# A change to a kernel

A Trainium2 kernel in raw Bass. Each change is traced through the code before it is run; then its result is given, and at the end why.

## The inputs

From the reference program:

~~~python
D_MODEL = 2048
BATCH = 1
SEQ = 256
DEPTH = 2
N_A_LAYERS = DEPTH // 2
N_B_LAYERS = DEPTH - N_A_LAYERS
MEM_LEN = 256
MEM_HEADS = 4
MEM_HEAD_DIM = 128
MEM_WIDTH = MEM_HEADS * MEM_HEAD_DIM
MIX_WIDTH = D_MODEL
POOL_WIDTH = MIX_WIDTH - MEM_WIDTH
POOL_WINDOWS = (2, 4, 8, 16)
N_POOL_GROUPS = len(POOL_WINDOWS)
POOL_GROUP = POOL_WIDTH // N_POOL_GROUPS
DIFF_HEAD_DIM = 64
DIFF_V_DIM = 2 * DIFF_HEAD_DIM
DIFF_HEADS = POOL_WIDTH // DIFF_V_DIM
DIFF_QK_WIDTH = DIFF_HEADS * DIFF_HEAD_DIM
DIFF_V_WIDTH = DIFF_HEADS * DIFF_V_DIM
KV_WIDTH = 2 * DIFF_QK_WIDTH + DIFF_V_WIDTH
ROPE_THETA = 500000.0
ROPE_DIM = DIFF_HEAD_DIM // 4
D_FF = 4 * D_MODEL
Q_BLOCK = 128
EPS = 1e-6
NEG_INF = -1e30
DEPTH_2 = 1
LRU_WIDTH = D_MODEL
LRU_BLOCKS = 16
LRU_BLOCK_DIM = LRU_WIDTH // LRU_BLOCKS
LRU_C = 8.0
CONV_WIDTH = 4
CONV_LEFT = 2
N_HEADS = 16
N_KV_HEADS = 4
HEAD_DIM = 128
GROUP = N_HEADS // N_KV_HEADS
ATTN_WIDTH = N_HEADS * HEAD_DIM
KV_WIDTH_2 = N_KV_HEADS * HEAD_DIM
def setup_inputs(seed=0):
    out = dict(first_inputs(seed))
    for name, value in second_inputs(seed + 1).items():
        if name != "x":
            out[name + "_2"] = value
    return out
def setup_inputs(seed=0):
    import zlib
    import numpy as np
    out = dict(_drawn_inputs(seed))
    spreads = {}
    factors = {'mix_norm': 5.922,
     'mem_norm': 8.0,
     'mem_q_norm': 8.0,
     'mem_k_norm': 8.0,
     'ffn_norm': 3.266,
     'kv_norm': 6.663,
     'k_norm': 8.0,
     'q_norm': 8.0,
     'subln_norm': 63.282,
     'norm_pre_w_2': 10.231,
     'conv_b_2': 16.898,
     'lru_b_r_2': 64.0,
     'lru_b_i_2': 64.0,
     'attn_sink_2': 200.0,
     'norm_post_w_2': 106.059}
    for name, (base, spread) in spreads.items():
        noise = np.random.default_rng([zlib.crc32(name.encode()), seed]).standard_normal(out[name].shape)
        drawn = base * np.exp(spread * noise) if base else spread * noise
        out[name] = __import__('jax').numpy.asarray(drawn.astype(out[name].dtype))
    for name, factor in factors.items():
        out[name] = (out[name] * factor).astype(out[name].dtype)
    return out
~~~

## The kernel

This version passes the check below. Parts that the changes do not touch are left out, as marked.

~~~python
import itertools
import math
from contextlib import ExitStack
import numpy as np
import concourse.bass as bass
from concourse import mybir
P = 128
TOK = 256
TB = TOK // P
D = 2048
NK = D // P
GW = 512
SLAB_K = 2
# ... lines 14 to 24 left out
DH, DK, DV = 12, 64, 128
# ... lines 26 to 53 left out
def at(n):
    assert n > 0
    return n
# ... lines 57 to 67 left out
class Part:
    def __init__(self, pair, stage, j, v):
        self.pair, self.stage, self.j, self.v = pair, stage, j, v
        self.n = None
class Pair:
    def __init__(self, layer, chunk, src, col, first):
        self.layer, self.chunk, self.src, self.col, self.first = layer, chunk, src, col, first
# ... lines 75 to 77 left out
    def end(self, stage):
        return self.parts[stage, QUARTERS - 1].v
class Schedule:
    def __init__(self):
# ... lines 82 to 86 left out
        self.tails = 0
        self.turns = 0
        self.staged = 0
# ... lines 90 to 93 left out
        self.pairs = []
        self.stream = []
    def pair_of(self, layer, chunk, src, col, first, last):
        p = len(self.pairs)
        pair = Pair(layer, chunk, src, col, not any(q.layer == layer for q in self.pairs))
        self.pairs.append(pair)
        parts = list(itertools.product(STAGES, range(QUARTERS)))
        for i, (stage, j) in enumerate(parts):
            v = first + i * (last - first) // (len(parts) - 1)
            part = Part(p, stage, j, v)
            pair.parts[stage, j] = part
            self.parts.setdefault(v, []).append(part)
        return p
    def number_all(self):
        taken = [0] * RAW
        for v in range(NSLAB * len(self.groups)):
            for part in [None] + self.parts.get(v, []):
                t = Task(len(self.stream), v // NSLAB, v % NSLAB, part)
                if part is None:
                    of, _, _, _ = self.slab_of(t.g, t.s)
                    taken[t.slot] += SLAB_K if self.groups[of].pieces else 1
                else:
                    part.n = t.n
                    taken[t.slot] += part.stage != "p1"
# ... lines 118 to 125 left out
    def at(self, eng, slab, name, *args):
        self.steps[eng].setdefault(slab, []).append((name, args))
    def weave(self, a, b, first):
        order = [(a, k) for k in first[0]] + [(b, k) for k in first[0]]
        for part in first[1:]:
# ... lines 131 to 136 left out
    def end(self, g):
        return self.ends.get(g, NSLAB * (g + 1))
# ... lines 139 to 142 left out
    def epilogue(self, g, kind, *args, late=False):
        s = self.end(g)
        self.at("act", s + (2 if late else 1), "epi_" + kind, g, *args)
        self.at("dve", s + (3 if late else 1), "epi_" + kind, g, *args)
    def tail(self, slab_pe, slab_split, source, dst, kt, gain=None, lent=None):
# ... lines 148 to 155 left out
    def turned(self, slab_turn, slab_split, source, dst, kt, gain=None, room="u0"):
        t, n = self.tails, self.turns
        self.tails += 1
        self.turns += 1
        self.at("dve", slab_turn, "turn", t, source, room)
        self.at("pool", slab_turn, "shuffle", t, n, room)
        self.at("act", slab_split, "tail", t, dst, kt, gain, ("turned", n, room))
        self.at("dve", slab_split, "tail", t, dst, kt, gain, ("turned", n, room))
        return t
# ... lines 165 to 170 left out
    def grouped(self, j, p):
# ... lines 172 to 175 left out
        for name, off in (("smx", 4), ("prob", 5), ("turn", 5), ("o", 13), ("lo", 14)):
# ... lines 177 to 192 left out
    def pair(self, i, p, score, pt):
        for name, at in (("in", p), ("score", score), ("pt", pt)):
# ... lines 195 to 197 left out
        for name, at, a in (("smx", score + 3, 0), ("smx", score + 4, 1), ("prob", score + 5, 0),
                            ("prob", score + 6, 1)):
# ... lines 200 to 207 left out
        parts = {"q": ("sum", "root", "rope"), "k": ("sum", "root", "scale", "rope"), "mq": ("sum", "root")}
        n = self.norms
        self.norms += 1
        self.at("act", square, "norm_square", *what, n)
        for part, s in zip(parts.get(what[0], ("sum", "root", "scale")), slabs, strict=True):
            self.at("dve", s, "norm_" + part, *what, n)
MEMJ, MEM1J = 0, MH // 2
B2J = MEM1J + MH // 2
NJOB = B2J + H2 // 2
NPAIR = DH // 2
FF2_PAIR = ((0, 1, 2, 3, 4, 5), (6, 7))
FF2_LATE = ((0, 1, 2, 3), (4, 5), (6, 7))
FF2_EVEN = ((0, 1), (2, 3), (4, 5), (6, 7))
PAIRS = (0, 1, 1, 2)
STAGES = ("p1", "p2", "p5", "p3", "p6", "p7", "p4")
CHAIN = {"p1": 0, "p5": 1, "p6": 2, "p4": 3}
BLOCKS = {"p1": (0, 0), "p2": (1, 0), "p5": (0, 1), "p3": (1, 1), "p6": (1, 1), "p7": (0, 0), "p4": (1, 0)}
SUMS = {"p5": 0, "p7": 1, "p3": 2, "p6": 3}
QUARTERS = NK // 2 // SLAB_K
def plan():
    sc = Schedule()
    S = NSLAB
    g0 = sc.group("w_mem_kv0", 0, 0, 1)
    g1 = sc.group("w_mem_kv0", 0, GW, 1)
    for g, (a, b) in enumerate(((-1, -1), (-1, 0), (0, 2), (2, 4))):
        sc.tail(a, b, ("mem", g), 1, 4 * g, "mem0")
        sc.groups[g0].need[2 * g] = [("tail_lo", g + 1)]
    for i, s in enumerate((3, 5, 6, 7)):
        sc.at("act", s, "x_stat", 0, i)
    sc.at("dve", 8, "x_rstd", 0)
    sc.epilogue(g0, "memk")
    sc.epilogue(g1, "memv")
    for g, (a, b) in enumerate(((7, 9), (9, 11), (12, 14), (15, 17))):
        sc.tail(a, b, ("x0", g), 0, 4 * g, "mix0")
    for i, s in enumerate((10, 12, 13, 15)):
        sc.at("act", s, "x_stat", 1, i)
    sc.at("dve", 18, "x_rstd", 1)
    q = sc.group("w_in0", 0, POOLW, 0)
    sc.groups[q].need[0] = [("tail_lo", sc.tails - 1)]
    sc.groups[q].need[S - 2] = [("tail_lo", sc.tails)]
    sc.at("dve", S * q + 6, "lambda_sums")
    sc.at("act", S * q + 7, "lambda_exps")
    sc.at("dve", S * q + 8, "lambda_done")
    sc.at("dve", S * (q + 5) + 5, "rope_gains")
    sc.at("dve", S * (q + 6) + 7, "softplus", 0)
    sc.at("dve", S * (q + 7), "softplus", 1)
    us = [sc.group("w_in0", 0, GW * i, 0) for i in range(3)]
    sc.epilogue(q, "store", "u", 1, POOLW)
    for i, g in enumerate(us):
        sc.epilogue(g, "store", "u", 1, GW * i)
    sc.norm(("mk", 0, g0), S * g1 + 2, (S * g1 + 3, S * g1 + 4, S * g1 + 5))
    sc.at("pe", S * q + 3, "mk_tp", 0)
    sc.at("act", S * q + 5, "mk_t", 0)
    sc.norm(("mq", 0, q), S * us[0] + 2, (S * us[0] + 3, S * us[0] + 4))
    sc.attention(MEMJ, S * us[0] + 4)
    sc.attention(MEMJ + 1, S * us[1] + 4)
    out0 = us[2] + 1
    sc.info["x0_tail"] = sc.tails
    for i, p in enumerate((S * us[1] + 2, S * us[2] + 2, S * out0 + 2, S * out0 + 6)):
        need = us[(PG * (i + 1) - 1) // GW]
        sc.at("pool", 0, "pool_w", i)
        sc.at("pe", p, "pool_mix", i, need)
        sc.at("act", p + 3, "pool_mid", i)
        sc.at("pe", p + 2, "pool_mm", i)
        sc.at("act", p + 5, "pool_hi", i)
        sc.at("dve", p + 5, "pool_lo", i)
    def project_out(layer, src, dst, rst_ffn, need, woven):
        gs = [sc.group(f"w_out{layer}", 0, GW * i, src) for i in range(4)]
        sc.weave(gs[0], gs[1], woven)
        for n, wanted in need:
            sc.groups[gs[0] + n // S].need[n % S] = [wanted]
        for i, g in enumerate(gs):
            e = sc.end(g)
            sc.epilogue(g, "add", GW * i)
            sc.at("act", e + 2, "x_stat", rst_ffn, i, g)
            if i < 3:
                sc.turned(e + 2, e + (12 if i == 1 else 9), ("x", i, g), dst, 4 * i, f"ffn{layer}", room=f"u{i % 2}")
            else:
                sc.tail(e + 3, e + 5, ("x", i, g), dst, 4 * i, f"ffn{layer}")
        sc.at("dve", S * (gs[3] + 1) + 3, "x_rstd", rst_ffn)
    def seven(layer, chunk, src, col, first, last):
        p = sc.pair_of(layer, chunk, src, col, first, last)
        pair = sc.pairs[p]
        sc.at("act", pair.end("p1") + 3, "part_p1", p)
        sc.at("dve", pair.end("p2") + 3, "part_c11", p)
        sc.at("act", pair.end("p5") + 3, "part_p5", p)
# ... lines 294 to 307 stand in the diff
            gs = [sc.group(f"w_ff1{layer}", 0, D * c + GW * i, a) for i in range(2 * count, 4)]
            if c == 0:
                sc.fed_late(gs[0])
                v = S * gs[0]
                for n in range(4):
                    sc.at("dve", v + 8 + n, "sum_full", n, sc.tails)
                for n in range(5):
                    sc.at("dve", v + 12 + n, "sum", n)
                for n in range(4):
                    sc.at("act", v + (13, 14, 16, 17)[n], "sum_hi", layer, n)
                    sc.at("dve", v + (14, 15, 17, 18)[n], "sum_lo", layer, n)
# ... lines 319 to 325 stand in the diff
                late = 1 if count else 0
                sc.at("act", e + 1, "epi_relu2", g, rst, sc.staged, sc.tails)
                sc.at("act", e + 1 + late, "epi_square", g, sc.tails)
                sc.turned(e + 2 + late, e + 9 + late, ("staged", sc.staged), z, 4 * (2 * count + i))
                sc.staged += 1
            fs = [sc.group(f"w_ff2{layer}", D * c, GW * i, z) for i in range(4)]
            f = S * fs[0]
            sc.weave(fs[0], fs[1], FF2_PAIR if count < 2 else FF2_LATE)
            at_need = ((0, 2), (4, 1), (12, 0)) if count < 2 else ((0, 3), (2, 2), (8, 1), (12, 0))
            for n, left in at_need:
# ... lines 336 to 346 stand in the diff
                drain(q, "n1", rst, z, 12, f + 38, f + 44)
            for i, g in enumerate(fs):
                e = sc.end(g)
                sc.epilogue(g, "add", GW * i)
                if c < NCHUNK - 1:
                    continue
                sc.at("act", e + 2, "x_stat", next_rst, i, g)
                if i < 3:
                    sc.turned(e + 2, e + (12 if i == 1 else 9), ("x", i, g), a, 4 * i, next_gain, room=f"u{i % 2}")
                else:
                    sc.tail(e + 3, e + 5, ("x", i, g), a, 4 * i, next_gain)
        sc.at("dve", S * (fs[3] + 1) + 3, "x_rstd", next_rst)
    project_out(0, 1, 0, 2, need=[(0, ("att_lo", MEMJ + 2)), (4, ("pool_lo", 1)), (5, ("pool_lo", 2)),
                                  (10, ("pool_lo", 3)), (12, ("pool_lo", 4))],
                woven=((6, 7), (0, 1, 2), (3,), (4, 5)))
    ffn(0, 2, 0, 1, 3, None)
    def mixed(w, col, fold, pieces=None):
        return sc.group(w, 0, col, 0, pieces=pieces, fold=fold)
    k0 = mixed("w_kv", 0, "kv", True)
    w = S * k0
    q0 = mixed("w_in1", 0, "mix1", True)
    v0 = mixed("w_kv", 2 * QKW, "kv")
    mq = mixed("w_in1", POOLW, "mix1")
    m0 = sc.group("w_mem_kv1", 0, 0, 1)
    m1 = sc.group("w_mem_kv1", 0, GW, 1)
    k1 = mixed("w_kv", 256, "kv", True)
    q1 = mixed("w_in1", 256, "mix1", True)
    k2 = mixed("w_kv", 512, "kv", True)
    q2 = mixed("w_in1", 512, "mix1", True)
    v1 = mixed("w_kv", 2 * QKW + GW, "kv")
    v2 = mixed("w_kv", 2 * QKW + 2 * GW, "kv")
    sc.info.update(mem=(g0, m0), v=(v0, v1, v2), pv=(None, v1, None))
    sc.fed_late(k0)
    sc.info["head_tail"] = sc.tails
    for i in range(4):
        sc.at("pool", w + (0, 1, 7, 15)[i], "mem_again", i, sc.tails)
        sc.turned(w + 6 + 8 * i, w + 14 + 8 * i, ("mem1", i), 1, 4 * i, "mem1", room="values")
        sc.groups[m0].need[2 * i] = [("tail_lo", sc.tails)]
    for i, (kg, qg, vg) in enumerate(((k0, q0, v0), (k1, q1, v1), (k2, q2, v2))):
        sc.epilogue(kg, "store2", "kv", 3, 256 * i)
        sc.epilogue(qg, "store2", "u", 3, 256 * i)
        sc.epilogue(vg, "store", "kv", 3, 2 * QKW + GW * i)
    sc.epilogue(mq, "store", "u", 3, POOLW)
    sc.epilogue(m0, "memk")
    sc.epilogue(m1, "memv")
    def slabs(*a):
        return [w + i for i in a]
    sc.norm(("k", 0, k0), w + 9, slabs(10, 11, 12, 13))
    sc.norm(("q", 0, q0), w + 17, slabs(18, 19, 20))
    sc.pair(0, w + 21, w + 22, w + 28)
    sc.pair(1, w + 28, w + 30, w + 36)
    sc.norm(("mq", 1, mq), w + 33, slabs(38, 39))
    sc.norm(("mk", 1, m0), w + 41, slabs(42, 43, 44))
    sc.quad(0, w + 38)
    sc.at("pe", w + 46, "mk_tp", 1)
    sc.at("act", w + 49, "mk_t", 1)
    sc.norm(("sub", 0, None), w + 45, slabs(46, 47, 48))
    sc.roomy(MEM1J, w + 48)
    sc.tail(w + 52, w + 54, ("sub", 0), 1, 0, "subln", lent=m1)
    sc.roomy(MEM1J + 1, w + 58)
    sc.norm(("k", 1, k1), w + 60, slabs(61, 62, 64, 65))
    sc.norm(("q", 1, q1), w + 65, slabs(66, 67, 68))
    sc.pair(2, w + 69, w + 70, w + 76)
    sc.norm(("k", 2, k2), w + 76, slabs(77, 78, 79, 80))
    sc.pair(3, w + 76, w + 78, w + 84)
    sc.norm(("q", 2, q2), w + 83, slabs(85, 86, 87))
    sc.pair(4, w + 87, w + 88, w + 93)
    sc.quad(1, w + 90)
    sc.norm(("sub", 1, None), w + 93, slabs(95, 96, 97))
    sc.pair(5, w + 93, w + 95, w + 101)
    sc.tail(w + 98, w + 102, ("sub", 1), 1, 4, "subln", lent="sd")
    sc.quad(2, w + 102)
    sc.norm(("sub", 2, None), w + 105, slabs(106, 106, 106))
    sc.tail(w + 105, w + 108, ("sub", 2), 1, 8, "subln", lent="sd")
    project_out(1, 1, 0, 4, need=[(0, ("att_lo", B2J)), (4, ("tail_lo", sc.tails - 2)),
                                  (8, ("tail_lo", sc.tails - 1)), (12, ("tail_lo", sc.tails))],
                woven=((6, 7), (0, 1), (2, 3), (4, 5)))
    sc.groups[v2 + 1].need[0].append(("dif_o", 2))
    ffn(1, 4, 0, 1, 5, "pre")
    qs = [sc.group("w_in_2", 0, 2 * D + GW * i, 0) for i in range(4)]
# ... lines 427 to 448 left out
    for i, g in enumerate(ul):
        sc.epilogue(g, "stage", sc.tails, late=True)
        sc.turned(S * (g + 1) + 4, S * (g + 1) + 12, ("out", g), "ut", 4 * i, room="u1")
    gl = [sc.group("w_in_2", 0, D + GW * i, 0) for i in range(4)]
    for i, g in enumerate(gl):
        sc.epilogue(g, "silu", sc.halves, sc.tails, 4, 0, late=True)
        sc.turned(S * (g + 1) + 4, S * (g + 1) + 12, ("out", g), "gt", 4 * i, room="u1")
# ... lines 456 to 478 left out
    for i in range(4):
# ... lines 480 to 488 left out
        if i < 3:
            sc.turned(S * (b + 1) + 1, S * (b + 2) + 1, ("out", b), 0, 4 * i, room="kv")
# ... lines 491 to 502 left out
def build(nc, A, out):
    f32, f32r = mybir.dt.float32, mybir.dt.float32r
    ALU, ACT, AX = mybir.AluOpType, mybir.ActivationFunctionType, mybir.AxisListType
    sc = plan()
# ... lines 507 to 509 left out
    with ctx:
# ... lines 511 to 584 left out
        def bank(p, stage):
            n = {"p1": 0, "p6": 0, "p4": 0, "p2": 1, "p7": 1, "p5": 2, "p3": 3}[stage]
# ... lines 587 to 626 left out
        names = ("tail_tp", "tail_hi", "tail_lo", "shuffled", "heads_tp", "staged", "x_stat", "rstd_ok", "stage_th",
# ... lines 628 to 640 left out
                 "out_done", "sum_ok", "sum_hi", "sum_lo", "u3_ok", "part_p1", "part_p5", "part_p7", "part_c11", "part_q", "part_n2", "part_n1",
# ... lines 642 to 689 left out
        def block_of(part, stage):
            k, n = BLOCKS[stage]
            pair = sc.pairs[part.pair]
            row, col = P * (k * NK // 2 + SLAB_K * part.j), D * pair.chunk + pair.col + GW * (1 - n)
            return W[f"w_ff1{pair.layer}"][row:row + SLAB_K * P, col:col + GW].rearrange("(t p) n -> p t n", p=P)
        def chained(part, stage):
            if stage == "p1":
                return sm[f"chain_in{part.j}"], 16 * (part.pair + 1)
            return sm["chain_add"], QUARTERS * (3 * part.pair + CHAIN[stage] - 1) + part.j + 1
# ... lines 699 to 702 left out
        def source_ready(eng, src):
# ... lines 704 to 718 left out
            elif kind == "staged":
                eng.wait_ge(sm["staged"], at(src[1] + 1))
# ... lines 721 to 734 left out
        def _(sp):
            def slab(task):
                of, k, _, _ = sc.slab_of(task.g, task.s)
                of = sc.groups[of]
# ... lines 739 to 741 left out
                row = of.row + k * SLAB_K * P
                src = W[of.w][row:row + SLAB_K * P, :]
                if of.pieces:
                    src = src[:, 0:2 * QKW].rearrange("(t p) (m c) -> p t m c", p=P, m=2)
                    dst = dst.rearrange("p (t m c) -> p t m c", t=SLAB_K, m=2)
                    for k in range(SLAB_K):
                        sp.dma_start(dst[:, k], src[:, k, :, of.col:of.col + GW // 2])\
                            .then_inc(ld[task.slot], 16)
                else:
                    sp.dma_start(in_rows(dst), src[:, of.col:of.col + GW].rearrange("(t p) n -> p t n", p=P))\
                        .then_inc(ld[task.slot], 16)
            def part_load(task):
                part = task.part
                if part.stage == "p1":
                    pair = sc.pairs[part.pair]
                    if pair.first:
                        sp.wait_ge(sm["sum_lo"], 4 * (pair.layer + 1))
                    else:
                        sp.wait_ge(w_lo, sc.pairs[part.pair - 1].parts["p4", part.j].n + 1)
                    sp.dma_start(in_rows(chain_raw[part.j]), block_of(part, "p1"))\
# ... lines 762 to 783 left out
        def _(pool):
# ... lines 785 to 863 left out
            def shuffle(t, n, room):
                blocks, turned = rooms[room]
# ... lines 866 to 872 left out
                for q in range(4):
                    for d in range(4):
                        to = turned[32 * d:32 * (d + 1), 256 * q:256 * (q + 1)]
                        of = blocks[32 * q:32 * (q + 1), 256 * d:256 * (d + 1)]
                        if t is None:
                            to = in_blocks(turned[32 * d:32 * (d + 1), :])[:, :, q, :]
                            of = of.rearrange("p (n t) -> p n t", t=32)
                        dma(to, of).then_inc(sm["shuffled"], 16)
# ... lines 881 to 888 left out
        def _(act):
# ... lines 890 to 895 left out
            def hi(task, fold=None):
# ... lines 897 to 902 left out
                elif part and part.stage == "p7":
                    act.wait_ge(sm["u3_ok"], QUARTERS * part.pair + part.j + 1)
# ... lines 905 to 914 left out
            def acc_of(g):
                act.wait_ge(mm, sc.done(sc.end(g)))
                return acc[g % 2], out_of[g % 2]
            def sum_hi(layer, i):
                act.wait_ge(sm["sum_ok"], 4 * layer + i + 1)
                A_(sums[i][0][:], chain_raw[3 - i], ACT.Copy).then_inc(sm["sum_hi"], 1)
            def part_p1(p):
                act.wait_ge(mm, sc.pairs[p].last("p1"))
                if p:
                    act.wait_ge(sm["part_relu"], 2 * p)
                A_(first_c[:], bank(p, "p1"), ACT.Copy).then_inc(sm["part_p1"], 1)
            def part_p5(p):
                act.wait_ge(mm, sc.pairs[p].last("p5"))
                A_(mixed_c[:], bank(p, "p5"), ACT.Copy).then_inc(sm["part_p5"], 1)
            def part_p7(p, staged):
                act.wait_ge(mm, sc.pairs[p].last("p7"))
                act.wait_ge(sm["staged"], staged)
                A_(stage_a[:, GW:2 * GW], bank(p, "p7"), ACT.Copy).then_inc(sm["part_p7"], 1)
# ... lines 933 to 946 left out
            def part_square(p, of, q, tails):
                act.wait_ge(sm["part_relu"], 2 * p + (1 if of == "n2" else 2))
                act.wait_ge(sm["tail_tp"], tails)
                A_(stage_b[:], stage_a[:], ACT.Square).then_inc(sm["staged"], 1)
            def epi_square(g, tails):
                act.wait_ge(*gout(g))
                act.wait_ge(sm["tail_tp"], at(tails))
                A_(stage_b[:], stage_a[:], ACT.Square).then_inc(sm["staged"], 1)
# ... lines 955 to 982 left out
            def epi_relu2(g, k, q, tails=None):
                act.wait_ge(sm["rstd_ok"], at(k + 1))
                if at_least_one(q):
                    act.wait_ge(sm["staged"], at(q))
# ... lines 987 to 1175 left out
            steps = dict(sum_hi=sum_hi, part_p1=part_p1, part_p5=part_p5, part_p7=part_p7, relu_n2=relu_n2, relu_n1=relu_n1, lambda_exps=lambda_exps, norm_square=norm_square, epi_memk=epi_memk, epi_memv=epi_memv,
                         epi_store=epi_store, epi_store2=epi_store2,
                         epi_relu2=epi_relu2, epi_square=epi_square, part_square=part_square,
# ... lines 1179 to 1204 left out
        def _(dve):
# ... lines 1206 to 1228 left out
            def chain_sum(task):
# ... lines 1230 to 1232 left out
                dve.wait_ge(*(chained(task.part, "p1")))
                V.tensor_tensor(t, t, raw[:, c], ALU.add).then_inc(sm["chain_add"], 1)
            def acc_of(g):
                dve.wait_ge(mm, sc.done(sc.end(g)))
# ... lines 1237 to 1258 left out
            def sum_lo(layer, i):
                dve.wait_ge(sm["sum_hi"], 4 * layer + i + 1)
                h, l = sums[i]
                V.tensor_tensor(l[:], chain_raw[3 - i], h[:].bitcast(f32), ALU.subtract).then_inc(sm["sum_lo"], 1)
            def part_c11(p):
                dve.wait_ge(mm, sc.pairs[p].last("p2"))
                dve.wait_ge(sm["part_p1"], p + 1)
                V.tensor_tensor(first_c[:], bank(p, "p2"), first_c[:], ALU.add).then_inc(sm["part_c11"], 1)
            def part_q(p):
                dve.wait_ge(mm, sc.pairs[p].last("p6"))
                dve.wait_ge(sm["part_p5"], p + 1)
                V.tensor_tensor(mixed_c[:], bank(p, "p6"), mixed_c[:], ALU.add).then_inc(sm["part_q"], 1)
            def part_n2(p):
                dve.wait_ge(mm, sc.pairs[p].last("p7"))
                dve.wait_ge(sm["part_q"], p + 1)
                V.tensor_tensor(stage_a[:, 0:GW], bank(p, "p3"), mixed_c[:], ALU.add)
                V.tensor_tensor(stage_a[:, GW:2 * GW], bank(p, "p7"), mixed_c[:], ALU.add).then_inc(sm["part_n2"], 1)
            def part_n1(p):
                dve.wait_ge(mm, sc.pairs[p].last("p4"))
                dve.wait_ge(sm["part_p7"], p + 1)
                t = stage_a[:, GW:2 * GW]
                V.tensor_tensor(t, bank(p, "p4"), t, ALU.add).then_inc(sm["part_n1"], 1)
            def rms(dst, ssq, n, count):
                v, h = small[:, 130:130 + count], small[:, 146:146 + count]
# ... lines 1283 to 1373 left out
            def turn(t, source, room):
# ... lines 1375 to 1689 left out
            steps = dict(sum_full=sum_full, sum=sum_, sum_lo=sum_lo, part_c11=part_c11, part_q=part_q, part_n2=part_n2,
# ... lines 1691 to 1693 left out
                         tail=tail, turn=turn, turn_heads=turn_heads, norm_sum=norm_sum, norm_root=norm_root, norm_scale=norm_scale,
# ... lines 1695 to 1706 left out
            for task in sc.stream:
                lo(task, None if task.part else sc.groups[task.g].fold)
                ahead = sc.stream[task.n + 2] if task.n + 2 < len(sc.stream) else task
                if ahead.part and ahead.part.stage == "p7":
                    u3(ahead)
                elif ahead.part and ahead.part.stage in ("p5", "p6", "p4"):
# ... lines 1713 to 1730 left out
        def _(pe):
# ... lines 1732 to 1750 left out
            def slab(task):
                of, k, begins, ends = sc.slab_of(task.g, task.s)
                pe.wait_ge(w_lo, task.n + 1)
                a = acc[of % 2]
                if begins:
                    if of >= 2:
                        pe.wait_ge(out_of[of % 2], of // 2)
                    if of in sc.lent:
                        pe.wait_ge(sm["tail_lo"], sc.lent[of])
                h, l = sets[sc.groups[of].src]
                for t, c in rows_of(task.slot):
                    kt = k * SLAB_K + t
                    for b in range(TB):
                        tok = slice(TOK * kt + P * b, TOK * kt + P * (b + 1))
                        first, last = begins and t == 0, ends and t == SLAB_K - 1
                        o = a[:, GW * b:GW * (b + 1)]
                        T.matmul(o, h[:, tok], whi[:, c], start=first, stop=False)
# ... lines 1768 to 1770 left out
            def factor(part, kt):
# ... lines 1772 to 1775 left out
                kt, b = {"p1": (kt, 0), "p2": (NK // 2 + kt, 0), "p4": (NK // 2 + kt, 1)}[part.stage]
                h, l = sets[sc.pairs[part.pair].src]
                c = slice(TOK * kt + P * b, TOK * kt + P * (b + 1))
                return h[:, c], l[:, c]
            def part_slab(task):
                part = task.part
                p, stage = part.pair, part.stage
                o = bank(p, stage)
                fresh = stage not in ("p6", "p4")
                pe.wait_ge(w_lo, task.n + 1)
                if part.j == 0:
                    if stage == "p1" and p:
# ... lines 1788 to 1790 left out
                    elif stage == "p6":
                        pe.wait_ge(sm["part_p1"], p + 1)
                    elif stage == "p7":
                        pe.wait_ge(sm["part_c11"], p + 1)
                    elif stage == "p4":
                        pe.wait_ge(sm["part_q"], p + 1)
                for t, c in rows_of(task.slot):
                    h, l = factor(part, part.j * SLAB_K + t)
                    first = fresh and part.j == 0 and t == 0
                    last = part.j == QUARTERS - 1 and t == SLAB_K - 1
                    T.matmul(o, h, whi[:, c], start=first, stop=False, skip_group_check=True)
# ... lines 1802 to 1865 left out
            def att_pv(j):
# ... lines 1867 to 1877 left out
                for of, to, c in parts:
                    for k in range(2):
                        v = mkv[:, 2 * GW + GW * k + c:2 * GW + GW * k + c + P]
                        p = pt[:, k, of:to] if j < B2J else qt[:, k]
                        ins = T.matmul(att_bank(j)[:, P * of:P * to], v, p, start=k == 0, stop=k == 1)
# ... lines 1883 to 1898 left out
            def dif_score(i):
# ... lines 1900 to 1906 left out
                for r in range(4):
                    kc = 4 * P + 2 * P * (r // 2)
                    for hh in range(2):
                        of = slice(DK * hh, DK * (hh + 1))
                        ins = T.matmul(causal(pair_score[hh], r), qk[of, P * r:P * (r + 1)],
                                       qk[of, kc:kc + P * (r % 2 + 1)], start=True, stop=True)
# ... lines 1913 to 1920 left out
            def dif_pv(i):
                pe.wait_ge(sm["dif_ptc"], 2 * i + 2)
                pe.wait_ge(*gout(sc.info["v"][i]))
                for h in range(4):
                    pt = pair_t(2 * i + h // 2)[:, h % 2]
                    for b, k, first, last in ((0, 0, True, True), (1, 0, True, False), (1, 1, False, True)):
# ... lines 1927 to 1929 left out
                        ins = T.matmul(quad_bank(i)[:, t:t + P], pt[:, o:o + P], kv[:, c:c + DV], start=first,
# ... lines 1931 to 1981 left out
            for task in sc.stream:
# ... lines 1983 to 1989 left out
                for name, count in sc.groups[g].need.get(s, ()):
                    pe.wait_ge(sm[name], at(count))
# ... lines 1992 to 2053 left out
~~~

## The check

Each version is built for the chip and then run in the instruction-level simulator with its race detector on. The run must end, and the outputs must be finite and agree with the reference within bounds. A version can fail by a data race, a semaphore race, a deadlock, NaN or inf, wrong values, a read of memory that it has not written, or a refusal by the build. The simulator fills memory that was never written with NaN and refuses most reads of bytes that still belong to an earlier tile.

## Change 1, to the kernel above

~~~diff
--- before.py
+++ after.py
@@ -294,14 +294,17 @@
         sc.at("dve", pair.end("p6") + 3, "part_q", p)
         return p
     def drain(p, of, rst, z, kt, turn, split):
-        add = sc.pairs[p].end("p7" if of == "n2" else "p4") + 3
+        pair = sc.pairs[p]
+        add = pair.end("p7") + 3
+        if of == "n1":
+            add = max(pair.end("p4") + 3, add + 5)
         sc.at("dve", add, "part_" + of, p)
-        sc.at("act", add + 1, "relu_" + of, p, rst)
-        sc.at("act", add + 3, "part_square", p, of, sc.staged, sc.tails)
-        sc.turned(turn, split, ("staged", sc.staged), z, kt)
+        sc.at("act", add + 2, "relu_" + of, p, rst)
+        sc.at("act", add + 2, "part_square", p, of, sc.staged, sc.tails)
+        sc.turned(max(turn, add + 3), split, ("staged", sc.staged), z, kt)
         sc.staged += 1
         if of == "n2":
-            sc.at("act", add + 4, "part_p7", p, sc.staged)
+            sc.at("act", add + 3, "part_p7", p, sc.staged)
     def ffn(layer, rst, a, z, next_rst, next_gain):
         waiting = []
         for c, count in enumerate(PAIRS):
@@ -319,7 +322,7 @@
             elif count == 1:
                 v = S * gs[0]
                 p, = waiting
-                drain(p, "n2", rst, z, 0, sc.pairs[p].end("p7") + 7, v + 1)
+                drain(p, "n2", rst, z, 0, f + 11, v + 1)
                 drain(p, "n1", rst, z, 4, v + 2, v + 9)
             for i, g in enumerate(gs):
                 e = S * (g + 1)
@@ -336,11 +339,12 @@
                 sc.groups[fs[n // S]].need[n % S] = [("tail_lo", sc.tails - left)]
             more = PAIRS[c + 1] if c < NCHUNK - 1 else 0
             if more == 1:
-                waiting = [seven(layer, c + 1, a, 0, f - (11 if c == 0 else 14), f + 26)]
+                waiting = [seven(layer, c + 1, a, 0, f - (11, 14, 2)[count if c else 0], f + 26)]
             elif more == 2:
                 sc.weave(fs[2], fs[3], FF2_EVEN)
-                p = seven(layer, c + 1, a, 0, f - 21, f + 5)
-                q = seven(layer, c + 1, a, 2 * GW, f + 6, f + 29)
+                first, middle = (f - 21, f + 6) if c else (f - 11, f + 9)
+                p = seven(layer, c + 1, a, 0, first, middle - 1)
+                q = seven(layer, c + 1, a, 2 * GW, middle, f + 29)
                 drain(p, "n2", rst, z, 0, f + 11, f + 23)
                 drain(p, "n1", rst, z, 4, f + 24, f + 29)
                 drain(q, "n2", rst, z, 8, f + 31, f + 37)
~~~

### Trace

1. The diff, hunk by hunk.
 - `drain`: `add` for n1 becomes the later of the old slab and p7's add + 5. `relu_*` moves from add+1 to add+2, `part_square` from add+3 to add+2, and `part_p7` from add+4 to add+3. The turn is now at least add+3. It touches `stage_a`, `stage_b`, `first_c`/`mixed_c` and a room's blocks, with the semaphores `part_n2`, `part_n1`, `part_relu`, `staged`, `part_p7` and `tail_tp`.
 - `ffn`, count 1: the n2 turn is requested at `f + 11` instead of `end("p7") + 7`.
 - `ffn`, `more`: the start of a pair comes from a tuple index, and the two-pair case uses `first, middle`.

2. Constants: NK = 16 and SLAB_K = 2, so QUARTERS = 16 // 2 // 2 = 4. A pair has 7 × 4 = 28 parts, with v = first + i·(last−first)//27. The ends are p1 at i=3, p2 at 7, p5 at 11, p3 at 15, p6 at 19, p7 at 23 and p4 at 27.

3. Does the third hunk move any part? PAIRS = (0, 1, 1, 2).
 - c=0, more=1: index 0 gives 11, as before.
 - c=1, more=1, count=1: index 1 gives 14, as before.
 - c=2, more=2: c is non-zero, so `first, middle` = f−21, f+6. That gives p from f−21 to f+5 and q from f+6 to f+29, both as before.

 Entry 2 of the tuple and the pair (f−11, f+9) are never selected. Part positions do not change in either layer.

4. Second hunk: is `f` defined at the count-1 drain? At c=1 it holds the value assigned in trip c=0, so it names that trip's `S * fs[0]`. For that pair (first f−11, span 37), p7 ends at f + (23·37//27 − 11) = f+20 and p4 at f+26.
 - n2: add f+23, `relu_n2` f+25, `part_square` f+25, `part_p7` f+26, turn max(f+11, f+26) = f+26. The old turn was at f+27.
 - n1: add max(f+29, f+28) = f+29, relu and square f+31. With eight slabs per group v = f+32, so the turn is at f+34.

 `at` appends relu before square in one slab, so the square's wait `2 * p + 1` is met by the earlier ACT step. `part_p7` follows the square and waits on `staged`. The turn waits on `staged`, whose producer sits a slab earlier. No cycle shows here.

5. The middle trip, c=2, drains a pair with first f−14 and span 40. p7 ends at f + (920//27 − 14) = f+20 and p4 at f+26, so the slabs are those of step 4 and the same order holds.

6. The two-pair drains, which run in the trip c=2.
 - Pair p, span 26: p7 ends at f−21+22 = f+1 and p4 at f+5. n2: add f+4, relu and square f+6, `part_p7` f+7, turn f+11.
 - n1 of p: add = max(f+8, f+4+5) = f+9. `relu_n1` and `part_square` land at f+11. Before the change, `part_n1` was at f+8, `relu_n1` at f+9 and the square at f+11.
 - Pair q, span 23: p1 ends at f+6 + 3·23//27 = f+6+2 = f+8. p7 ends at f+25 and p4 at f+29.

7. Who else uses ACT at slab f+11? `seven` registers `sc.at("act", pair.end("p1") + 3, "part_p1", p)`, which for q is slab f+11, the slab to which `relu_n1(p)` has just moved. The question is the order of these two and what they wait for.

8. Order inside the slab: `self.steps[eng].setdefault(slab, []).append((name, args))` keeps registration order. The code calls `p = seven(...)`, then `q = seven(...)`, and only then `drain(p, "n2", ...)` and `drain(p, "n1", ...)`. So the ACT list at f+11 holds `part_p1(q)` ahead of `relu_n1(p)` and `part_square(p, "n1")`. The loop that walks ACT's list is left out; the list as built has this order, and nothing printed sorts it.

9. What `part_p1(q)` waits for: `if p: act.wait_ge(sm["part_relu"], 2 * p)`. In layer 0 the pairs are numbered 0 (c=1), 1 (c=2), 2 (p) and 3 (q), so the wait is for 6. The producers are the relu steps, two per pair: `part_square` waits for `2 * p + 1` after n2 and `2 * p + 2` after n1. Up to `relu_n2` of pair 2 the count is 2·2+1 = 5. The sixth increment belongs to `relu_n1(2)`, which is behind the waiting instruction on the same ACT stream. The relu bodies are left out, but those two thresholds fix the count.

10. Can anything let the sixth come earlier? Both relus are registered on "act" only, and the Trainium skill's overview gives each engine one instruction stream with its own program counter, with semaphores as the only cross-engine link. A wait at the head of ACT's stream therefore keeps the later `relu_n1(2)` from being issued. Formerly `relu_n1` stood at f+9, two slabs ahead of `part_p1(q)`, so the value 6 was reached first.

11. Consequence on the other engines: `part_c11(q)` on DVE waits for `part_p1 >= 4`, and PE's p6 of q waits on `part_p1`. Both stall behind ACT. No value is spoiled beforehand, since the stall happens at a wait, before q's write of `first_c`.

12. The remaining places. q's own drains: n2 add f+28, relu and square f+30, turn f+31; n1 add max(f+32, f+33) = f+33, relu and square f+35, turn f+38. No later pair's `part_p1` shares those slabs in this layer. Layer 1's first pair has p1 much later, so it would not meet the same tie. Layer 1's own two-pair trip has the same arithmetic and would tie again. In the count-1 trips the next pair's p1 comes far after the drained pair's f+31 relu: its start is 14 slabs before the next `f`, which is past the two ff1 groups' first slabs (f+32+16−14 = f+34), and its `part_p1` is at f+41.

13. Weighing: the moves in the single-pair trips stay ordered, and the third hunk is inert. The n1 relu of the first of two pairs, pushed from f+9 to f+11, falls behind `part_p1` of the second pair, which needs it. That is independent of timing and present in layer 0 already. The forecast is a hang on ACT: `part_relu` stays at 5 while 6 is awaited.

Verdict before the run: it deadlocks (chance of passing: 5 in 100).

### Result

The version deadlocked.

~~~text
DeadlockException: Deadlock detected!
simulate(): machine quiescent with 32 timeline(s) still parked — deadlock:
  core 0 I-17899: parked on SemWait { wait: SyncWait { sync_type: semaphore, id: 105, ant_name: Some("w_lo"), wait_mode: sem_ge_imm, wait_value: Some(311), wait_reg: None }, receive_overhead_ns: 29 }
  core 0 I-2675: parked on SemWait { wait: SyncWait { sync_type: semaphore, id: 109, ant_name: Some("tail_tp"), wait_mode: sem_ge_imm, wait_value: Some(26), wait_reg: None }, receive_overhead_ns: 8 }
  core 0 I-5126: parked on SemWait { wait: SyncWait { sync_type: semaphore, id: 213, ant_name: Some("part_relu"), wait_mode: sem_ge_imm, wait_value: Some(6), wait_reg: None }, receive_overhead_ns: 8 }
  core 0 I-692: parked on SemWait { wait: SyncWait { sync_type: semaphore, id: 10
~~~

## Trying a fix

Steps 8 and 9 found it: `part_relu` awaiting 6 is `part_p1` of pair 3, queued at f+11 ahead of `relu_n1` of pair 2. The `relu_` line must place n1 at add+1, f+10; `w_lo` 311 and `tail_tp` 26 likely follow. The message is cut.

~~~diff
--- before.py
+++ after.py
@@ -300,5 +300,5 @@
             add = max(pair.end("p4") + 3, add + 5)
         sc.at("dve", add, "part_" + of, p)
-        sc.at("act", add + 2, "relu_" + of, p, rst)
+        sc.at("act", add + (1 if of == "n1" else 2), "relu_" + of, p, rst)
         sc.at("act", add + 2, "part_square", p, of, sc.staged, sc.tails)
         sc.turned(max(turn, add + 3), split, ("staged", sc.staged), z, kt)
~~~

`relu_n1` of pair 2 now stands at f+10, after `part_n1` on DVE at f+9 and before `part_p1` of pair 3, so `part_relu` reaches 6; layer 1 follows the same arithmetic. The square stays at f+11, where it stood before the change, beside the n2 turn it likely needs through `tail_tp`. The risk is a left-out wait that the earlier `part_p7` or later `part_n1` disturbs further on; the ordering argument outweighs it. Chance of passing: 85 in 100.

The patched version passed the check.

The pass confirms that listing `relu_n1` before `part_p1` cures the deadlock, in both layers; the patched version was not run on a chip. No wait is added, but the patch lists the n1 relu one slab earlier in every drain, also in those where nothing tied. It gives up only the later slab of the n1 relu; the n2 relu keeps it. The cause's "must place n1 at add+1" is too strong: listing `part_p1` after `relu_n1` would also remove this fault. The third hunk, inert here, is not proven.

## Why change 1 failed

A waiter listed ahead of its own producer in one engine's stream hangs. The rule comes from the code's list order together with the Trainium skill's overview: each engine has its own instruction stream and program counter. Before the change, add+1 with the n1 add at f+8 put `relu_n1` at f+9, two slabs ahead of `part_p1` of q. A chip would therefore hang too (not run).

The trace in hindsight. The forecast was right, by the right cause. Steps 7 to 10 decided it.

Step 12 is false where it says, for the count-1 trips, "its start is 14 slabs before the next `f`" and "its `part_p1` is at f+41". That holds for trip c=1 only. In trip c=2 the next pair starts 21 slabs before, at f+48−21 = f+27. Its p1 ends at f+29, and its `part_p1` is at f+32, one slab after the relu at f+31. So in that trip it is also false that the next pair's p1 "comes far after the drained pair's f+31 relu": its slabs, f+27 to f+29, come before it. In the patched version that relu is at f+30.

Steps 8 and 9 leaned on the left-out ACT loop and relu bodies; the result and the one-line repair bear both out. The layer 1 tie of step 12 was not reached; the patched version removes it as well, with `relu_n1` at f+10.

To carry over. When a change delays a step that increments a semaphore, recompute the slab of every step on the same engine that waits for that count; where the slabs tie, read the registration order. A waiter in an earlier slab, or registered first in the same slab, hangs if the count it awaits needs an increment that stands behind it in that stream.
